# A change to a kernel

A Trainium2 kernel in raw Bass. Each change is traced through the code before it is run; then its result is given, and at the end why.

## The inputs

From the reference program:

~~~python
D_MODEL = 1024
BATCH = 1
SEQ = 256
DEPTH = 1
CTX_LEN = 256
GRID_W = 64
D_FOURIER = D_MODEL // 2
FOURIER_GROUPS = 4
FOURIER_GROUP_DIM = D_FOURIER // FOURIER_GROUPS
D_REC = D_MODEL - D_FOURIER
REC_HEADS = 4
REC_HEAD_DIM = D_REC // REC_HEADS
CHUNK = 64
SUB_CHUNK = 16
N_EXPERTS = 16
EC_CAPACITY_FACTOR = 2
D_EXPERT = 2816
NORM_EPS = 1e-6
D_IN = D_FOURIER + 5 * D_REC
N_ADA = 6
HEAD_DIM = 64
N_ATTN_HEADS = (D_MODEL // 2) // HEAD_DIM
ATTN_WIDTH = N_ATTN_HEADS * HEAD_DIM
MOBA_BLOCK = 256
MOBA_TOPK = 3
Q_CHUNK = 128
SGU_WIDTH = D_MODEL // 2
N_SGU_GROUPS = 8
SGU_GROUP_DIM = SGU_WIDTH // N_SGU_GROUPS
SGU_CHUNK = 128
D_FF = 4 * D_MODEL
N_MOD = 6
IN_WIDTH = 3 * ATTN_WIDTH + 2 * SGU_WIDTH + 2 * D_MODEL
EPS = 1e-6
_first_inputs = second_inputs
_narrow_inputs = second_inputs
DEPTH_3 = 2
N_ATT_HEADS = 8
ATT_WIDTH = N_ATT_HEADS * HEAD_DIM
N_CONV_GROUPS = 8
CONV_WIDTH = 512
MIX_WIDTH = ATT_WIDTH + CONV_WIDTH
IN_COLS = 4 * ATT_WIDTH + 4 * CONV_WIDTH
def setup_inputs(seed=0):
    out = dict(first_inputs(seed))
    for name, value in second_inputs(seed + 1).items():
        if name != "x":
            out[name + "_2"] = value
    for name, value in third_inputs(seed + 2).items():
        if name != "x":
            out[name + "_3"] = value
    return out
def setup_inputs(seed=0):
    import zlib
    import numpy as np
    out = dict(_drawn_inputs(seed))
    spreads = {}
    factors = {'ctx': 2.885,
     'c_ctx': 3.389,
     'g_mix': 4.074,
     'lb_logits': 3.625,
     'g_rec': 7.449,
     'g_ffn': 3.747,
     'b_ada_3': 8.0,
     'pre_norm_g_3': 7.95,
     'rel_bias_3': 8.0,
     'post_norm_g_3': 8.0}
    for name, (base, spread) in spreads.items():
        noise = np.random.default_rng([zlib.crc32(name.encode()), seed]).standard_normal(out[name].shape)
        drawn = base * np.exp(spread * noise) if base else spread * noise
        out[name] = jnp.asarray(drawn.astype(out[name].dtype))
    for name, factor in factors.items():
        out[name] = (out[name] * factor).astype(out[name].dtype)
    return out
~~~

## The kernel

This version passes the check below. Parts that the changes do not touch are left out, as marked.

~~~python
from contextlib import ExitStack
import numpy as np
import concourse.bass as bass
from concourse import mybir
F32 = mybir.dt.float32
F32R = mybir.dt.float32r
I32 = mybir.dt.int32
ALU = mybir.AluOpType
ACT = mybir.ActivationFunctionType
AX_X = mybir.AxisListType.X
P = 128
T = 256
NT = T // P
D = 1024
KD = D // P
EPS = 1e-6
HEADS = 4
EXPERTS = 16
SLOTS = 2 * T // EXPERTS
F_EXP = 2816
CG = 4
FJ = F_EXP // CG
FC = F_EXP // P
# ... lines 24 to 27 left out
WCOL = 384
UNIT = KD * WCOL
RING = 4
HI = 4
ADA_PASS = 3072
ADA_J = ADA_PASS // CG
EXP_UNITS = 24
LEVELS = 8
# ... lines 36 to 46 left out
CCOL = {}
_at = 0
for _n, _k in CONSTS:
    CCOL[_n] = (_at, _k)
    _at += _k
NCONST = _at
def constants():
    out = np.zeros((P, NCONST), np.float32)
    def put(name, a):
        at, k = CCOL[name]
        out[:, at:at + k] = np.asarray(a).reshape(P, k)
    i = np.arange(P)
    t = np.arange(T)
    put("ident", np.eye(P))
    put("ones", np.ones((P, P)))
    ang = 2 * np.pi * (np.outer(i, i) % P) / P
    put("dft_feat", np.concatenate([np.cos(ang), np.sin(ang)], 1))
# ... lines 64 to 67 left out
    put("causal", np.where(t[None, :] <= t[:, None], 0.0, NEG).reshape(NT, P, T).transpose(1, 0, 2))
    put("tri", (i[:, None] <= i[None, :]).astype(np.float32))
    put("slots", np.broadcast_to(np.arange(1, SLOTS + 1), (P, SLOTS)))
    lv = np.zeros((P, LEVELS, P))
    for n in range(LEVELS - 1):
# ... lines 73 to 75 left out
    lv[:, LEVELS - 1] = np.eye(P)
    put("levels", lv)
    off = np.arange(-(T - 1), T)
    n = np.abs(off)
    large = 8 + (np.log(np.maximum(n, 1).astype(np.float32) / np.float32(8)) / np.float32(np.log(128.0))
                 * np.float32(8)).astype(np.int32)
    bucket = np.where(off > 0, 16, 0) + np.where(n < 8, n, np.minimum(large, 15))
    count = sum(((n <= w // 2) & (n % d == 0)).astype(int) for w, d in ((128, 1), (512, 4), (2048, 16)))
    offsets = np.zeros((33, 512), np.float32)
# ... lines 85 to 96 stand in the diff
TAIL = 1
PAIRS = ATT // 2
IN3_ORDER = (0, 1, 2, 3, 4, 5, 6, 8, 9, 7, 10)
OUT3_ORDER = (0, 1, 2, 4, 5, 6, 7, 3)
UCOL = T + 2
class Plan:
    def __init__(self):
        self.n = 0
        self.ready = {}
        self.fill = [0] * SLOTS_ALL
        self.last = [None] * SLOTS_ALL
        self.before = {}
        self.where = {}
        self.used = {}
        self.counts = {"unit_used": 0, "ada_used": 0}
        self.turn = 0
# ... lines 113 to 115 left out
    def unit(self, dmas=1, by="unit_used", at=None):
        u = self.n
        self.n += 1
        if at is None:
            at = CYCLE[self.turn % RING]
            self.turn += 1
        self.where[u], self.before[u], self.last[at] = at, self.last[at], u
        self.fill[at] += 16 * dmas
        self.ready[u] = self.fill[at]
        self.counts[by] += 1
        self.used[u] = by, self.counts[by]
        return u
# ... lines 128 to 139 left out
    def dense(self, cols, kinds, turned=(), after=lambda i: None, flips=(), spare=(), order=None, pieces_of=None):
# ... lines 141 to 149 left out
        for n, k, inside in [pieces[i] for i in order or range(len(pieces))]:
# ... lines 151 to 166 left out
            if len(units) == 1:
                for it, bank in zip(items[1:], spare):
# ... lines 169 to 185 left out
def build(nc, inp, scratch, out):
    plan = Plan()
    ada = [[plan.unit() for _ in range(KD)]]
    ada.append([])
    def ada_after(i):
        if i < KD:
            ada[1].append(plan.unit())
# ... lines 193 to 203 stand in the diff
    for c0 in range(0, D, WCOL):
        w = min(WCOL, D - c0)
        u = plan.unit(2)
        ns = range(c0 // P, (c0 + w) // P)
        proj2.append(dict(u=u, c0=c0, w=w, items=[
            plan.block(u, n == ns[-1] and s == 1, n=n, col=n * P - c0, src=s) for s in (0, 1) for n in ns]))
    out2 = plan.dense(D, lambda n: ["merged"])
    ff1 = plan.dense(FF, lambda n: ["lat"], spare=(6, 7))
    ff2 = []
    for c0 in range(0, D, WCOL):
        w = min(WCOL, D - c0)
        us = []
        for _ in range(FF // D):
            us.append(plan.unit())
            if len(ada[5]) < KD:
                ada[5].append(plan.unit())
        ns = range(c0 // P, (c0 + w) // P)
        at = []
        for u in us:
            at.append([])
            for n in ns:
                if u == us[-1]:
                    it = plan.block(u, n == ns[-1], n=n, col=n * P - c0)
                    at[-1].append((it, plan.split(u, n * P - c0, w, it["done"])))
                else:
                    at[-1].append((None, plan.split(u, n * P - c0, w, plan.step(u, n == ns[-1]))))
        ff2.append(dict(us=us, c0=c0, w=w, at=at, items=[it for it, _ in at[-1]]))
    in3, out3 = [], []
    for _ in range(LAYERS3):
        in3.append(plan.dense(FF, lambda n: ["lat"], flips=[(FLIP_AT, "v")], spare=(6, 7), order=IN3_ORDER))
        out3.append(plan.dense(D, lambda n: ["cat"]))
    starts = {"in1": in1[0]["items"][0]["s"], "out1": out1[0]["items"][0]["s"], "in2": in2[0]["items"][0]["s"],
              "out2": out2[0]["items"][0]["s"], "ff1": ff1[0]["items"][0]["s"], "end": len(plan.splits)}
    ctx = ExitStack()
    with ctx:
        sems = {}
        def S(name):
            if name not in sems:
                sems[name] = ctx.enter_context(nc.semaphore(name))
            return sems[name]
        w_ready = [S(f"w_ready{i}") for i in range(SLOTS_ALL)]
        def sb(name, shape, dt=F32):
# ... lines 246 to 249 left out
        with nc.sbuf_tensor("w_hi_raw", [P, HI * KD * P], F32) as w_raw_t:
            w_raw = w_raw_t[:]
# ... lines 252 to 254 left out
        const = sb("const", [P, NCONST])
# ... lines 256 to 260 left out
        rs = sb("rs", [P, HEADS * T])
# ... lines 262 to 265 left out
        tail = sb("tail", [P, 776 + 1024])
# ... lines 267 to 276 left out
        u_lo = arena_parts("u_lo", 6 * 1024, KD * UCOL)
        arena = sb("arena", [P, 26 * 1024 + 64])
        ps = ctx.enter_context(nc.psum_tensor("ps", [P, 8, 512], F32))
        def ar(at, *shape):
            n = 1
            for s in shape:
                n *= s
            a = arena[:, at:at + n]
            if len(shape) == 2:
                a = a.rearrange("p (a b) -> p a b", a=shape[0])
            if len(shape) == 3:
                a = a.rearrange("p (a b c) -> p a b c", a=shape[0], b=shape[1])
            return a
        def C(name):
            at, k = CCOL[name]
            return const[:, at:at + k]
        ident, ones = C("ident"), C("ones")
        def V(name, n=0, k=1):
            return vec[:, VCOL[name] + n:VCOL[name] + n + k]
        K1 = 1024
        SQ = ar(0, KD, T)
# ... lines 298 to 305 left out
        U = ar(18 * K1, HEADS, T)
        Q = ar(19 * K1, HEADS, T)
        VT = ar(20 * K1, NT, 512)
        VC = ar(21 * K1, NT, 512)
        SG = ar(22 * K1, HEADS, T)
# ... lines 311 to 314 left out
        DFT = ar(2 * K1, NT, HEADS, T)
        QG = ar(0, 8, T)
        AT = ar(6 * K1, NT, HEADS, T)
        KT = ar(8 * K1, NT, 8, P)
        S0 = ar(14 * K1, 8, P)
        ROOTS = ar(0, NT * HEADS, P)
# ... lines 321 to 341 stand in the diff
        RELB = ar(22 * K1 + 512, ATT, P // ATT)
        OFFS = ar(25 * K1 + 512, 512)
# ... lines 344 to 350 stand in the diff
        UA = ar(9 * K1, 4, T)
        VS = ar(10 * K1, NT, 512)
        GA = ar(11 * K1, KD, T)
        GB = ar(13 * K1, KD, T)
# ... lines 355 to 383 left out
        R = rs[:, 0:UCOL]
        R_FIRST = rs[:, 512:512 + T]
        SUM2 = rs[:, 768:768 + T]
# ... lines 387 to 389 left out
        def slot(u, *shape, of=None):
            n = 1
            for s in shape:
                n *= s
            a = SLOT[plan.where[u]][:, 0:n] if of is None else of[:, plan.where[u], 0:n]
            if len(shape) == 2:
                return a.rearrange("p (a b) -> p a b", a=shape[0])
# ... lines 397 to 408 stand in the diff
            def load(u, dst, src):
                if plan.before[u] is not None:
                    name, n = plan.used[plan.before[u]]
                    sp.wait_ge(S(name), n)
                sp.dma_start(dst, src).then_inc(w_ready[plan.where[u]], 16)
            def load_ada(p, which=range(KD)):
                w, h = [(inp["w_ada"][0], 0), (inp["w_ada"][0], 1), (inp["w_ada_2"][0], 0),
                        (inp["w_ada_2"][0], 1), (inp["w_ada_3"][0], 0), (inp["w_ada_3"][1], 0)][p]
                for kc in which:
                    u = ada[p][kc]
                    load(u, slot(u, ADA_PASS), w[kc * P:(kc + 1) * P, h * ADA_PASS:(h + 1) * ADA_PASS])
# ... lines 420 to 424 left out
            sp.dma_start(X[:], inp["xT"]).then_inc(S("x_in"), 16)
            sp.dma_start(vec[:], inp["vec"]).then_inc(S("vec_in"), 16)
            sp.dma_start(const[:, 0:2 * P], inp["const"][:, 0:2 * P]).then_inc(S("small_in"), 16)
            sp.dma_start(CTX, inp["ctxT"]).then_inc(S("x_in"), 16)
            sp.dma_start(REL[0:33, :], inp["rel"]).then_inc(S("rel_in"), 16)
            sp.dma_start(OFFS[0:33, :], inp["offsets"]).then_inc(S("rel_in"), 16)
            load_ada(0)
            def after_in1(i):
                if i < KD:
                    load_ada(1, [i])
                if i == 2:
                    sp.dma_start(const[:, 2 * P:], inp["const"][:, 2 * P:]).then_inc(S("const_in"), 16)
                    sp.dma_start(WF, inp["w_fourier"][0].rearrange("g c d -> c g d")).then_inc(S("late_in"), 16)
                    sp.dma_start(WR[:], inp["w_router"][0].rearrange("(k p) e -> p k e", p=P)).then_inc(S("late_in"), 16)
            load_dense(in1, inp["w_in"][0], after_in1)
            for p in (2, 3):
                load_ada(p)
            load_dense(out1, inp["w_out"][0])
# ... lines 443 to 445 left out
            def load_expert(i):
                e, k = divmod(i, EXP_UNITS)
                if k < 16:
                    load(exp0 + i, slot(exp0 + i, F_EXP), (gate if k < 8 else up)[e, :, k % 8, :])
                else:
                    c0 = 3 * (k - 16)
                    c1 = min(c0 + 3, FC)
                    load(exp0 + i, slot(exp0 + i, (c1 - c0) * D), down[e, :, c0 * D:c1 * D])
# ... lines 454 to 471 stand in the diff
            sp.wait_ge(S(used_by[0]), used_by[1])
            view = inp["w_in_2"][0].rearrange("(k p) n -> p k n", p=P)
            for it in first["items"]:
                c = it["col"]
                sp.dma_start(slot(first["u"], KD, first["w"])[:, :, c:c + P],
                             view[:, :, first["c0"] + c:first["c0"] + c + P]).then_inc(S(plan.splits[it["s"]]["landed"]), 16)
# ... lines 478 to 486 left out
            v = inp["w_ff2_2"][0].rearrange("(b k p) n -> b p k n", b=FF // D, p=P)
            for i, g in enumerate(ff2):
                for b, u in enumerate(g["us"]):
                    load(u, slot(u, KD, g["w"]), v[b, :, :, g["c0"]:g["c0"] + g["w"]])
                    load_ada(5, range(KD)[4 * i + b:4 * i + b + 1])
# ... lines 492 to 494 left out
            for c in range(0, KD, 2):
                sp.wait_ge(S("x_final"), c + 2)
                sp.dma_start(out[:, c:c + 2, :], X[:, c:c + 2, :]).then_inc(S("stored"), 16)
            sp.wait_ge(S("stored"), 16 * KD // 2)
        @block.tensor
        def _(pe):
            def unit_ready(u):
                pe.wait_ge(w_ready[plan.where[u]], plan.ready[u])
            def count(ins, name):
                ins.then_inc(S(name), 1)
            def ada_unit(p, kc):
                u = ada[p][kc]
                unit_ready(u)
                if kc == 0 and p > 0:
                    pe.wait_ge(S("rows_out"), p)
                for i in range(2):
                    for j in range(CG):
                        at = ADA_J * j + ADA_J // 2 * i
                        m = pe.matmul(ps[32 * j:32 * j + 32, 6 + i, 0:ADA_J // 2], conds[:, kc, :],
                                      slot(u, ADA_PASS)[:, at:at + ADA_J // 2], start=(kc == 0),
                                      stop=(kc == KD - 1), skip_group_check=True)
                count(m, "unit_used")
            def turn(p):
                pe.wait_ge(S("rows_out"), p + 1)
                if p > 0:
                    pe.wait_ge(S("mod_ready"), p)
# ... lines 521 to 610 left out
            def raised_dense(units, two):
                def each(k, i):
# ... lines 613 to 640 left out
            pe.wait_ge(S("mod_ready"), 1)
# ... lines 642 to 649 left out
            def fill(k):
                for _ in range(k):
                    if todo:
                        p, kc = todo.pop(0)
# ... lines 654 to 684 left out
            for n in range(LEVELS):
                if n >= 1:
                    pe.wait_ge(S("qk_ready"), n)
                    pe.wait_ge(S("level_out"), n)
                base = 2 * ((n + 1) % 2)
                if n < LEVELS - 1:
                    mm = 1 << n
                    for t in range(NT):
                        for h in range(HEADS):
# ... lines 694 to 699 left out
                else:
                    for h in range(HEADS):
# ... lines 702 to 705 left out
                count(m, "level")
                if 2 <= n < 6:
# ... lines 708 to 711 left out
                    for g in range(4):
                        m = pe.transpose(ps[:, 5, P * g:P * g + P],
                                         KGC[:, 4 * (i % 2) + g, P * (i // 2):P * (i // 2) + P], ident)
                    count(m, "kt")
                if n >= 6:
# ... lines 717 to 724 left out
                    count(m, "s0")
                fill(2 if n < LEVELS - 1 else 0)
            pe.wait_ge(S("level_out"), LEVELS + 1)
            pe.wait_ge(S("s0_out"), 2)
            for h in range(HEADS):
                for t in range(NT):
# ... lines 731 to 750 stand in the diff
                for t in range(NT):
                    m = pe.matmul(ps[:, 4 + t, 0:16], H[:, k, P * t:P * t + P], WR[:, k, :],
                                  start=(k == 0), stop=(k == KD - 1))
            count(m, "logits")
            for t in range(NT):
                for k in range(KD):
                    m = pe.transpose(ps[:, 2 * t + k // 4, P * (k % 4):P * (k % 4) + P], H[:, k, P * t:P * t + P], ident)
            count(m, "h_turned")
            pe.wait_ge(S("aff"), 1)
# ... lines 760 to 766 stand in the diff
                m = pe.transpose(ps[:, 5, 16 * t:16 * t + 16], POS[0:16, P * t:P * t + P], ident[0:16, 0:16])
            count(m, "pos_turned")
            ada_unit(4, 6)
            pe.wait_ge(S("sel"), 1)
            pe.wait_ge(S("h_tok"), 4)
            for c in range(KD):
                for t in range(NT):
                    m = pe.matmul(ps[:, 3, SLOTS * c:SLOTS * c + SLOTS], HTOK[:, t, P * c:P * c + P], SEL[:, t, 0, :],
# ... lines 775 to 810 stand in the diff
                    s = plan.where[exp0 + k]
                    pe.wait_ge(w_ready[s], e * (16 * EXP_UNITS // SLOTS_ALL) + plan.ready[exp0 + k])
                    for i in range(2):
                        for j in range(CG):
                            at = FJ * j + FJ // 2 * i
                            m = pe.matmul(ps[32 * j:32 * j + 32, 2 * (k // 8) + i, 0:FJ // 2], XCUR[:, k % 8, :],
                                          SLOT[s][:, at:at + FJ // 2], start=(k % 8 == 0), stop=(k % 8 == 7),
                                          skip_group_check=True)
                    count(m, "unit_used")
                    each(k)
                pe.wait_ge(S("hid_t"), e + 1)
                pe.wait_ge(S("acc_done"), e + 1)
                for k in range(16, EXP_UNITS):
                    s = plan.where[exp0 + k]
                    pe.wait_ge(w_ready[s], e * (16 * EXP_UNITS // SLOTS_ALL) + plan.ready[exp0 + k])
                    c0 = 3 * (k - 16)
                    for c in range(c0, min(c0 + 3, FC)):
                        for j in range(CG):
                            at = D * (c - c0) + T * j
# ... lines 830 to 835 stand in the diff
                    for j in range(CG):
                        m = pe.matmul(ps[:, 4 + j, T * i:T * i + T], YE[32 * j:32 * j + 32, P * i:P * i + P],
                                      PGCUR[32 * j:32 * j + 32, :], start=True, stop=True)
# ... lines 839 to 846 stand in the diff
                for _ in range(QKV):
                    next(rest)
                def scores(c):
                    n = heads_done[0] + 2 * c
# ... lines 851 to 858 left out
                    count(m, "scores")
                def turn_probs(h):
# ... lines 861 to 864 left out
                    for kt in range(NT):
                        for t in range(NT):
                            m = pe.transpose(ps[:, 6, T * kt + P * t:T * kt + P * t + P],
                                             SC[:, n % 2, T * t + P * kt:T * t + P * kt + P], ident)
                    count(m, "pt")
                def values(c):
# ... lines 871 to 876 left out
                    for kt in range(NT):
                        for i in range(2):
                            m = pe.matmul(ps[64 * i:64 * i + 64, 7, 0:T], VA[:, kt, P * c + 64 * i:P * c + 64 * i + 64],
                                          PT[:, i, T * kt:T * kt + T], start=(kt == 0), stop=(kt == 1),
                                          skip_group_check=True)
                    count(m, "ao")
                def blocks(k):
                    for _ in range(k):
# ... lines 885 to 946 left out
        def _(act):
            made = {}
            def link(ins, name):
                made[name] = made.get(name, 0) + 1
                ins.then_inc(S(name), 1)
                act.wait_ge(S(name), made[name])
            def mark(ins, name):
                made[name] = made.get(name, 0) + 1
                ins.then_inc(S(name), 1)
# ... lines 956 to 962 left out
            def high_parts(end, group_end="end"):
                while split_next[0] < min(end, starts[group_end]):
# ... lines 965 to 968 left out
                    else:
                        act.wait_ge(w_ready[plan.where[c["u"]]], plan.ready[c["u"]])
                    if s >= HI:
                        act.wait_ge(S(plan.splits[s - HI]["done"][0]), plan.splits[s - HI]["done"][1])
# ... lines 973 to 985 left out
            def evacuate_scaled(it, dst, func=ACT.Identity, scale=1.0):
# ... lines 987 to 989 left out
                at = T if scale == 1.0 else T + 1
# ... lines 991 to 1042 left out
            def bias_row(h):
                r = P // ATT
                act.dma_start(scratch[h:h + 1, 0:P * 512].rearrange("a (r c j) -> (a r) c j", r=r, j=512)[:, :, 0:511],
                              BROW[r * h:r * h + r, 0:511].unsqueeze(1).broadcast_to([r, ATT, 511])).then_inc(S("bias_stored"), 16)
# ... lines 1047 to 1069 left out
            act.wait_ge(S("dft_feat"), 1)
            mark(act.activation(ar(2 * K1, 4, 512), ps[:, 0:4, :], ACT.Copy), "dft_out")
            act.wait_ge(S("dft_tok"), 1)
            mark(act.activation(Z, ps[:, 0:4, 0:T], ACT.Copy), "z_out")
            act.wait_ge(S("fourier"), 1)
            mark(act.activation(CAT[:, 0:HEADS, :], ps[:, 0:4, 0:T], ACT.Copy), "fourier_out")
            for i in range(4):
                act.wait_ge(S("kt"), i + 1)
                k = 4 * (i % 2)
                mark(act.activation(KT[:, i // 2, k:k + 4, :], ps[:, 5, :].rearrange("p (g d) -> p g d", g=4),
                                    ACT.Copy), "kt_out")
                if i == 0:
                    rows_out(2)
            for i in range(2):
                act.wait_ge(S("s0"), i + 1)
                mark(act.activation(S0[:, 4 * i:4 * i + 4, :], ps[:, 5, :].rearrange("p (g d) -> p g d", g=4),
                                    ACT.Copy), "s0_out")
# ... lines 1087 to 1089 left out
            high_parts(starts["out1"] + 3)
            act.preload_act_table(ACT.Sqrt)
            act.wait_ge(S("o_mean"), 1)
            mark(act.activation(rs[:, 0:NT * HEADS], rs[:, 0:NT * HEADS], ACT.Sqrt), "o_rooted")
            for g in out1:
                for it in g["items"]:
                    high_parts(it["s"] + HI, group[0])
                    act.wait_ge(S("evacuated"), it["b"] + 1)
                    mark(act.activation(SQ[:, it["n"], :], X[:, it["n"], :], ACT.Square), "x_squared")
# ... lines 1099 to 1101 left out
            for t in range(NT):
                mark(act.activation(AFF[:, t, :], AFF[:, t, :], ACT.Exp, bias=small[:, 40 + t:41 + t],
                                    accum_out=small[:, 42 + t:43 + t]), "aff_exp")
            act.wait_ge(S("h_turned"), 1)
            for t in range(NT):
                for i in range(2):
                    mark(act.activation(HTOK[:, t, 512 * i:512 * i + 512], ps[:, 2 * t + i, :], ACT.Copy), "h_tok")
# ... lines 1109 to 1132 stand in the diff
            result(EXPERTS - 1)
            high_parts(starts["in2"] + 3)
            for c in range(KD):
                raise_x(S_IN2, c, "x_new", c + 1)
            act.preload_act_table(ACT.Sqrt)
# ... lines 1138 to 1141 left out
            def flip_out(it):
                act.wait_ge(S(it["done"][0]), it["done"][1])
                mark(act.activation({"v": VA, "vs": VS}[it["flip"]][:, it["t"], :], ps[:, it["bank"], :], ACT.Copy),
# ... lines 1145 to 1175 left out
            def softmax_exp(rest, units, between=lambda h: None):
# ... lines 1177 to 1195 left out
                for c in range(PAIRS):
                    more = c + 1 < PAIRS
# ... lines 1198 to 1234 left out
            for t in range(NT):
                at = T - 1 - P * t
# ... lines 1237 to 1285 left out
        def _(dve):
            made = {}
            def link(ins, name="dve_step"):
                made[name] = made.get(name, 0) + 1
                ins.then_inc(S(name), 1)
                dve.wait_ge(S(name), made[name])
            def waits(name, n):
                dve.wait_ge(S(name), n)
# ... lines 1294 to 1297 left out
            def low_parts(end, group_end=None):
                while split_next[0] < min(end, starts[group_end or group[0]]):
                    s = split_next[0]
                    c = plan.splits[s]
                    at = slice(c["col"], c["col"] + P)
# ... lines 1303 to 1366 left out
            def mark(ins, name):
                made[name] = made.get(name, 0) + 1
                ins.then_inc(S(name), 1)
# ... lines 1370 to 1485 left out
            def level_out(n, level):
                waits("level", n + 1)
                base = 2 * (n % 2)
                if level < LEVELS:
                    mask = C("levels")[:, P * level:P * level + P].bitcast(I32)
                    for t in range(NT):
                        link(dve.copy_predicated(AT[:, t, :, P * t:P * t + P],
                                                 mask.unsqueeze(1).broadcast_to([P, HEADS, P]),
                                                 ps[:, base + t, :].rearrange("p (h x) -> p h x", h=HEADS)),
                             "dve_step" if t == 0 else "level_out")
                else:
                    for d in range(2):
                        link(dve.tensor_copy(AT[:, d, :, P * (1 - d):P * (1 - d) + P],
                                             ps[:, base + d, :].rearrange("p (h x) -> p h x", h=HEADS)),
# ... lines 1500 to 1502 left out
            for n in range(LEVELS):
                level_out(n, LEVELS - 1 if n == 0 else n - 1)
                waits("level", n + 2)
# ... lines 1506 to 1510 left out
                for a, side in ((KG, 0), (QG, 1)) if n < LEVELS - 1 else ((QG, 1),):
                    for d in range(2):
# ... lines 1513 to 1515 left out
                        link(tt(v, v, tot.unsqueeze(2).broadcast_to([P, 2 * nb, m]), ALU.mult),
                             "qk_ready" if a is QG and d == 1 else "dve_step")
                if n < LEVELS - 1:
# ... lines 1519 to 1521 left out
                if n in (5, 7):
                    mod_in(n // 2)
            level_out(LEVELS, LEVELS)
            waits("fourier_out", 1)
# ... lines 1526 to 1535 stand in the diff
            waits("o_rooted", 1)
            link(dve.reciprocal(root, root))
            full = [P, NT * HEADS, P]
            link(tt(ROOTS, ident.unsqueeze(1).broadcast_to(full), root.unsqueeze(2).broadcast_to(full), ALU.mult),
# ... lines 1540 to 1546 stand in the diff
            residual(out1, mod[:, 0, 16:24])
            rms(X, V("g_ffn", 0, 8), mod[:, 1, 8:16])
            waits("logits", 1)
            waits("modulated", 3 * KD)
            link(dve.tensor_copy(AFF, ps[:, 4:6, 0:16]), "logits_read")
            link(dve.tensor_reduce(small[:, 38:40], AFF, AX_X, ALU.max))
# ... lines 1553 to 1556 left out
            for t in range(NT):
                link(ts(AFF[:, t, :], AFF[:, t, :], small[:, 38 + t:39 + t], None, ALU.mult),
                     "dve_step" if t == 0 else "aff")
            waits("aff_turned", 1)
            work, mask, pos, one = WORK[0:16, :], MASK[0:16, :], POS[0:16, :], ONE[0:16, :]
            link(dve.tensor_copy(work, ps[0:16, 5, 0:T]))
            for _ in range(SLOTS // 8):
# ... lines 1564 to 1567 left out
            link(tt(pos, pos, mask, ALU.mult), "pos")
            waits("pos_turned", 1)
            link(dve.tensor_copy(POST, ps[:, 5, 0:32].rearrange("p (t e) -> p t e", t=NT)))
            for t in range(NT):
                link(tt(SEL[:, t, :, :], POST[:, t, :].unsqueeze(2).broadcast_to([P, EXPERTS, SLOTS]),
# ... lines 1573 to 1582 stand in the diff
                waits("unit_used", e * EXP_UNITS + (pe0 + 16))
                tt(HID.rearrange("p (i f) -> p i f", i=2), SIL, ps[:, 2:4, 0:FJ // 2], ALU.mult).then_inc(S("hid_done"), 1)
                waits("hid_done", e + 2)
                dve.transpose(HIDT, HID.rearrange("p (q c) -> p c q", c=FC)).then_inc(S("hid_t"), 1)
                waits("scattered", e + 2)
                tt(moe, moe, ps[:, 4:8, :], ALU.add).then_inc(S("acc_done"), 1)
                waits("acc_done", e + 2)
            group[0] = "out2"
            for c in range(KD):
                link(stt(X[:, c, :], MOE[:, c, :], mod[:, 1, 16 + c:17 + c], X[:, c, :], ALU.mult, ALU.add))
            link(dve.memset(rs[:, T:UCOL], 1.0))
# ... lines 1594 to 1597 left out
            waits("sil", EXPERTS)
            waits("unit_used", pe0 + EXPERTS * EXP_UNITS - EXP_UNITS + 16)
            link(tt(HID.rearrange("p (i f) -> p i f", i=2), SIL, ps[:, 2:4, 0:FJ // 2], ALU.mult), "hid_last")
            dve.transpose(HIDT, HID.rearrange("p (q c) -> p c q", c=FC)).then_inc(S("hid_t"), 1)
            waits("unit_used", pe0 + EXPERTS * EXP_UNITS - 5)
            raised_shift(mod[:, 2, 0:8])
            low_parts(starts["in2"] + 2)
            waits("scattered", EXPERTS + 1)
# ... lines 1606 to 1615 left out
            for c in range(1, KD):
                if c > 1:
                    waits("sum1", made["sum1"])
                mark(tt(SQ[:, 0, :], SQ[:, 0, :], SQ[:, c, :], ALU.add), "sum1")
# ... lines 1620 to 1634 left out
            def softmax(units, bias, ao_out, between=lambda h: None, gain=None):
# ... lines 1636 to 1672 left out
                for c in range(PAIRS):
                    more = c + 1 < PAIRS
# ... lines 1675 to 1750 left out
            for l in range(LAYERS3):
# ... lines 1752 to 1806 left out
                for i in range(KD + 3):
                    if i < KD:
                        mark(tt(MIX3[:, i, :], MIX3[:, i, :], rs[:, 0:T], ALU.mult), "mixed")
# ... lines 1810 to 1818 left out
        def _(pool):
            made = {}
            def link(ins, name="pool_step"):
                made[name] = made.get(name, 0) + 1
                ins.then_inc(S(name), 1)
                pool.wait_ge(S(name), made[name])
# ... lines 1825 to 1832 left out
            for n in range(LEVELS):
# ... lines 1834 to 1836 left out
                for d in range(2):
                    v = KGC[:, 4 * d:4 * d + 4, :].rearrange("p g (b two m) -> p (g b) two m", two=2, m=m)[:, :, d, :]
                    tot = pair[:, 2 * nb * d:2 * nb * d + 2 * nb, 1 - d]
                    link(pool.tensor_tensor(v, v, tot.unsqueeze(2).broadcast_to([P, 2 * nb, m]), ALU.mult),
                         "kgc_ready" if n == LEVELS - 1 and d == 1 else "pool_step")
                if n < LEVELS - 1:
                    o = nxt[n % 2][:, 0:4 * nb]
# ... lines 1844 to 1861 stand in the diff
    import concourse.bacc as _bacc
    from concourse.bass_utils import run_bass_kernel_spmd as _run
    a = {k: np.asarray(v) for k, v in inputs.items()}
    def feature_major(x):
        return np.ascontiguousarray(x.reshape(T, KD, P).transpose(2, 1, 0))
    names = {n: n for n, _ in VECTORS}
    vec = np.concatenate([a[n].reshape(-1, P).T for n in names], 1)
    const, offsets = constants()
    arrays = {
        "xT": feature_major(a["x"]), "ctxT": feature_major(a["ctx"]),
        "vec": np.ascontiguousarray(vec), "const": const, "offsets": offsets,
        "rel": np.concatenate([a["rel_bias_3"], np.ones((1, ATT), np.float32)], 0),
        "w_sgu": np.ascontiguousarray(a["w_sgu_2"][0].transpose(2, 0, 1)),
        "g_sgu": np.ascontiguousarray(np.broadcast_to(a["g_sgu_2"], (P, 512))),
# ... lines 1876 to 1883 left out
    inp = {n: nc.dram_tensor("in_" + n, v.shape, mybir.dt.from_np(v.dtype), kind="ExternalInput").ap()
# ... lines 1885 to 1889 left out
    return np.ascontiguousarray(r.results[0]["out_xT"].transpose(2, 1, 0).reshape(1, T, D))
~~~

## The check

Each version is built for the chip and then run in the instruction-level simulator with its race detector on. The run must end, and the outputs must be finite and agree with the reference within bounds. A version can fail by a data race, a semaphore race, a deadlock, NaN or inf, wrong values, a read of memory that it has not written, or a refusal by the build. The simulator fills memory that was never written with NaN and refuses most reads of bytes that still belong to an earlier tile.

## Change 1, to the kernel above

~~~diff
--- before.py
+++ after.py
@@ -85,12 +85,9 @@
     offsets[bucket, np.arange(off.size)] = 1.0
     offsets[32, :off.size] = np.where(count > 0, np.log(np.maximum(count, 1)), NEG)
     return out, offsets
-SLOTS_ALL = 8
+SLOTS_ALL = 12
 CYCLE = (2, 3, 1, 0)
-EXP_CYCLE = (6, 7, 4) + CYCLE + (5,)
 BROW_AT = 4
-GATHER_BANK = (5, 7)
-GATES_BANK = (6, 4)
 QKV = 10
 FLIP_AT = 13
 FIRST_HEAD = 6
@@ -193,11 +190,15 @@
     in1 = plan.dense(3072, lambda n: ["lat", "ctx"] if 8 <= n < 20 else ["lat"], [(8, 12)], ada_after)
     assert len(ada[1]) == KD
     ada += [[plan.unit() for _ in range(KD)] for _ in range(2)]
+    spare = CYCLE[(plan.turn + 3) % RING]
+    ada += [[plan.unit(at=spare)], []]
     out1 = plan.dense(D, lambda n: ["cat"])
-    ada += [[plan.unit() for _ in range(KD)], []]
+    o0, o1, o2 = [plan.where[g["u"]] for g in out1]
+    ada[4] += [plan.unit(at=s) for s in (spare, o0, o1, o2, spare, o0, o1)]
+    exp_cycle = (11, 7, 9, 8, 10, 6, 4, 5, o2, spare, o0, o1)
     exp0, pe0 = plan.n, plan.counts["unit_used"]
     for i in range(EXPERTS * EXP_UNITS):
-        plan.unit(at=EXP_CYCLE[i % SLOTS_ALL])
+        plan.unit(at=exp_cycle[i % SLOTS_ALL])
     assert EXP_UNITS % SLOTS_ALL == 0
     in2 = plan.dense(4608, lambda n: ["lat"], flips=[(FLIP_AT, "v"), (21, "vs")], spare=(6, 7), pieces_of="in2_first")
     proj2 = []
@@ -321,21 +322,25 @@
         CAT = ar(4 * K1, KD, T)
         Z = ar(18 * K1, HEADS, T)
         WF = ar(24 * K1 + 512, HEADS, P)
-        HTOK = ar(2 * K1, NT, D)
-        XS = ar(8 * K1, KD, EXPERTS * SLOTS)
-        PG = ar(16 * K1, NT, EXPERTS, CG * SLOTS)
-        SEL = ar(1 * K1, NT, EXPERTS, SLOTS)
-        PGT = ar(12 * K1, EXPERTS, T)
-        SIL = ar(16 * K1, 2, FJ // 2)
-        HID = ar(17 * K1, FJ)
-        HIDT = ar(18 * K1, FC, SLOTS)
-        YE = ar(19 * K1, 256)
-        XCUR = ar(0, KD, SLOTS)
-        PGCUR = ar(19 * K1 + 512, T)
+        def over(name, at, *shape):
+            n = shape[0] if len(shape) == 1 else shape[0] * shape[1]
+            a = const[:, CCOL[name][0] + at:CCOL[name][0] + at + n]
+            return a if len(shape) == 1 else a.rearrange("p (a b) -> p a b", a=shape[0])
+        HTOK = ar(0, NT, D)
         MOE = ar(2 * K1, KD, T)
-        WORK = ar(256, T)
-        MASK = ar(512, T)
-        POS = ar(768, T)
+        SEL = ar(7 * K1, NT, EXPERTS, SLOTS)
+        XCUR = over("dft_feat", 0, KD, SLOTS)
+        PGCUR = over("dft_feat", 256, T)
+        HIDT = over("dft_feat", 512, FC, SLOTS)
+        WORK = over("levels", 0, T)
+        MASK = over("levels", 256, T)
+        POS = over("levels", 512, T)
+        PGRAW = over("levels", 768, NT, CG * SLOTS)
+        SIL = tail[:, 0:FJ].rearrange("p (a b) -> p a b", a=2)
+        HID = tail[:, FJ:2 * FJ]
+        YE = tail[:, 2 * FJ:2 * FJ + 256]
+        SELCUR = rs[:, 832:832 + NT * SLOTS].rearrange("p (t s) -> p t s", t=NT)
+        AFFCUR = rs[:, 896:896 + NT]
         AFF = rs[:, 512:544].rearrange("p (t e) -> p t e", t=NT)
         POST = rs[:, 544:576].rearrange("p (t e) -> p t e", t=NT)
         ONE = rs[:, 576:832]
@@ -344,7 +349,7 @@
         REL = ar(22 * K1, ATT)
         BROW = ar(25 * K1, 512)
         SLOT = [ring[:, i, :] for i in range(RING)] + \
-            [w_raw[:, 0:UNIT], ar(4 * K1, UNIT), ar(20 * K1, UNIT), ar(23 * K1, UNIT)]
+            [w_raw[:, 0:UNIT]] + [ar(i * K1, UNIT) for i in (4, 20, 23, 8, 11, 14, 17)]
         QA2 = ar(2 * K1, 4, T)
         KA2 = ar(3 * K1, 4, T)
         VA = ar(23 * K1 + 8, NT, 512)
@@ -397,12 +402,6 @@
             if len(shape) == 3:
                 return a.rearrange("p (a b c) -> p a b c", a=shape[0], b=shape[1])
             return a
-        def gate_selection(eng, t):
-            full = [P, EXPERTS, CG, SLOTS]
-            eng.tensor_tensor(PG[:, t, :, :].rearrange("p e (j s) -> p e j s", j=CG),
-                              SEL[:, t, :, :].unsqueeze(2).broadcast_to(full),
-                              AFF[:, t, :].unsqueeze(2).unsqueeze(3).broadcast_to(full),
-                              ALU.mult).then_inc(S(f"gated{t}"), 1)
         block = ctx.enter_context(nc.Block())
         @block.sync
         def _(sp):
@@ -454,18 +453,28 @@
             def used(u):
                 name, n = plan.used[u]
                 sp.wait_ge(S(name), n)
+            sp.wait_ge(S("kt"), 4)
+            load_expert(0)
             load_ada(4, range(1))
+            sp.wait_ge(S("level"), LEVELS + 1)
+            load_expert(2)
+            sp.wait_ge(S("qk_ready"), LEVELS)
             sp.wait_ge(S("bias_stored"), 16 * ATT)
+            load_expert(1)
+            sp.wait_ge(S("s0"), 2)
+            load_expert(3)
+            sp.wait_ge(S("o_done"), HEADS)
+            load_expert(4)
+            load_ada(4, range(1, 2))
             sp.wait_ge(S("x_split"), 3 * KD)
-            load_expert(0)
-            load_expert(1)
-            load_ada(4, range(1, 3))
+            load_expert(5)
+            load_ada(4, range(2, 4))
             used(out1[-1]["u"])
-            load_expert(2)
-            load_ada(4, range(3, KD))
+            load_expert(6)
+            load_ada(4, range(4, KD))
             sp.wait_ge(S("h_turned"), 1)
             load_expert(7)
-            for i in [3, 4, 5, 6] + list(range(8, EXPERTS * EXP_UNITS)):
+            for i in range(8, EXPERTS * EXP_UNITS):
                 load_expert(i)
             first = in2[0]
             used_by = plan.used[plan.before[first["u"]]]
@@ -731,20 +740,21 @@
                     pe.matmul(ps[:, h, 0:T], VT[:, t, P * h:P * h + P], AT[:, t, h, :], start=(t == 0), stop=False)
                 for d in range(2):
                     m = pe.matmul(ps[:, h, 0:T], S0[:, 4 * d + h, :], QG[:, 4 * d + h, :], start=False, stop=(d == 1))
-            count(m, "o_done")
-            pe.wait_ge(S("o_squared"), 1)
-            for t in range(NT):
-                for h in range(HEADS):
+                count(m, "o_done")
+            for h in range(HEADS):
+                pe.wait_ge(S("o_squared"), h + 1)
+                for t in range(NT):
                     m = pe.matmul(ps[:, 5, HEADS * t + h:HEADS * t + h + 1], SQ[:, h, P * t:P * t + P], ones[:, 0:1],
                                   start=True, stop=True)
             count(m, "o_summed")
+            ada_unit(4, 0)
             pe.wait_ge(S("o_diagonal"), 1)
             for t in range(NT):
-                m = pe.matmul(ps[:, 6 + t, :], ones, ROOTS[:, HEADS * t:HEADS * t + HEADS, :], start=True, stop=True)
+                m = pe.matmul(ps[:, 4 + t, :], ones, ROOTS[:, HEADS * t:HEADS * t + HEADS, :], start=True, stop=True)
             count(m, "o_spread")
             dense(out1)
             column_sums(False)
-            for kc in range(3):
+            for kc in range(1, 4):
                 ada_unit(4, kc)
             for k in range(KD):
                 pe.wait_ge(S("modulated"), 2 * KD + k + 1)
@@ -760,7 +770,7 @@
             for t in range(NT):
                 m = pe.transpose(ps[0:16, 5, P * t:P * t + P], AFF[:, t, :], ident)
             count(m, "aff_turned")
-            for kc in range(3, 6):
+            for kc in range(4, 6):
                 ada_unit(4, kc)
             pe.wait_ge(S("pos"), 1)
             for t in range(NT):
@@ -775,36 +785,26 @@
                                   start=(t == 0), stop=(t == NT - 1))
             count(m, "x_first")
             ada_unit(4, 7)
-            def gather(c):
-                if c >= 2:
-                    pe.wait_ge(S("xs_out"), c - 1)
+            def turn_gates(e):
+                pe.wait_ge(S("pg_raw"), e + 1)
                 for t in range(NT):
-                    m = pe.matmul(ps[:, GATHER_BANK[c % 2], :], HTOK[:, t, P * c:P * c + P], SEL[:, t, :, :],
-                                  start=(t == 0), stop=(t == NT - 1))
-                count(m, "xs")
-            def turn_gates(g):
-                if g == 0:
+                    m = pe.transpose(ps[:, 6, P * t:P * t + P], PGRAW[:, t, :], ident)
+                count(m, "gates")
+            def gather(e, c):
+                if c == 0:
+                    pe.wait_ge(S("sel_cur"), e + 1)
+                for i in (c, c + 1):
                     for t in range(NT):
-                        pe.wait_ge(S(f"gated{t}"), 1)
-                if g == 1:
-                    pe.wait_ge(S("mod_ready"), 5)
-                if g >= 2:
-                    pe.wait_ge(S("pgt_out"), g - 1)
-                for i in range(2):
-                    for t in range(NT):
-                        m = pe.transpose(ps[:, GATES_BANK[g % 2], T * i + P * t:T * i + P * t + P],
-                                         PG[:, t, 2 * g + i, :], ident)
-                count(m, "pgt")
+                        m = pe.matmul(ps[:, 5, SLOTS * i:SLOTS * i + SLOTS], HTOK[:, t, P * i:P * i + P], SELCUR[:, t, :],
+                                      start=(t == 0), stop=(t == NT - 1))
+                if c == KD - 2:
+                    count(m, "gathered")
             def beside_first(k):
-                if k < 16 and k % 2 == 0:
-                    gather(k // 2)
                 if k == 0:
                     turn(4)
-                if k in (1, 3, 5, 7, 9, 11, 13):
-                    turn_gates(k // 2)
-                if k == 14:
-                    turn_gates(7)
-            def expert(e, each=lambda k: None):
+                if k == 8:
+                    pe.wait_ge(S("mod_ready"), 5)
+            def expert(e, each=lambda k: None, more=True):
                 pe.wait_ge(S("xcur"), e + 1)
                 pe.wait_ge(S("hid_done"), e + 1)
                 for k in range(16):
@@ -830,6 +830,12 @@
                             m = pe.matmul(ps[32 * j:32 * j + 32, 4, 0:T], HIDT[:, c, :], SLOT[s][:, at:at + T],
                                           start=(c == 0), stop=(c == FC - 1), skip_group_check=True)
                     count(m, "unit_used")
+                    if k == 16:
+                        turn_gates(e)
+                    if more and 17 <= k < 17 + KD // 2:
+                        gather(e, 2 * (k - 17))
+                if more:
+                    pe.wait_ge(S("xcur"), e + 2)
                 pe.wait_ge(S("ye"), e + 1)
                 pe.wait_ge(S("pgcur"), e + 1)
                 for i in range(2):
@@ -839,8 +845,9 @@
                 count(m, "scattered")
             pe.sem_inc(S("scattered"), 1)
             expert(0, beside_first)
-            with pe.Fori(1, EXPERTS) as e:
+            with pe.Fori(1, EXPERTS - 1) as e:
                 expert(e)
+            expert(EXPERTS - 1, more=False)
             rest = raised_dense(in2, True)
             heads_done = [0]
             def attention(rest, units, QA, KA):
@@ -1109,24 +1116,29 @@
             act.wait_ge(S("x_first"), 1)
             mark(act.activation(XCUR, ps[:, 3, 0:KD * SLOTS].rearrange("p (k s) -> p k s", k=KD), ACT.Copy), "xcur")
             rows_out(4)
-            for i in range(KD):
-                act.wait_ge(S("xs"), i + 1)
-                mark(act.activation(XS[:, i, :], ps[:, GATHER_BANK[i % 2], :], ACT.Copy), "xs_out")
-                act.wait_ge(S("pgt"), i + 1)
-                mark(act.activation(PGT[:, 2 * i:2 * i + 2, :],
-                                    ps[:, GATES_BANK[i % 2], :].rearrange("p (e t) -> p e t", e=2), ACT.Copy), "pgt_out")
             def gate(e):
                 act.wait_ge(S("unit_used"), e * EXP_UNITS + (pe0 + 8))
                 act.wait_ge(S("hid_done"), e + 1)
                 act.activation(SIL, ps[:, 0:2, 0:FJ // 2], ACT.Silu).then_inc(S("sil"), 1)
+            def gates_out(e):
+                act.wait_ge(S("gates"), e + 1)
+                act.wait_ge(S("scattered"), e + 1)
+                act.activation(PGCUR, ps[:, 6, 0:T], ACT.Copy).then_inc(S("pgcur"), 1)
+            def gathered_out(e):
+                act.wait_ge(S("gathered"), e + 1)
+                act.activation(XCUR, ps[:, 5, 0:KD * SLOTS].rearrange("p (k s) -> p k s", k=KD),
+                               ACT.Copy).then_inc(S("xcur"), 1)
             def result(e):
                 act.wait_ge(S("unit_used"), e * EXP_UNITS + (pe0 + EXP_UNITS))
                 act.wait_ge(S("scattered"), e + 1)
                 act.activation(YE, ps[:, 4, 0:T], ACT.Copy).then_inc(S("ye"), 1)
             with act.Fori(0, EXPERTS - 1) as e:
                 gate(e)
+                gates_out(e)
+                gathered_out(e)
                 result(e)
             gate(EXPERTS - 1)
+            gates_out(EXPERTS - 1)
             group[0] = "out2"
             act.wait_ge(S("unit_used"), pe0 + EXPERTS * EXP_UNITS - 5)
             high_parts(starts["in2"] + 1)
@@ -1526,10 +1538,11 @@
             split(CAT, 0, HEADS)
             group[0] = "in2"
             low_parts(starts["out1"] + 3)
-            waits("o_done", 1)
             O = ar(K1, HEADS, T)
-            link(dve.tensor_copy(O, ps[:, 0:4, 0:T]))
-            link(tt(SQ[:, 0:4, :], O, O, ALU.mult), "o_squared")
+            for h in range(HEADS):
+                waits("o_done", h + 1)
+                link(dve.tensor_copy(O[:, h, :], ps[:, h, 0:T]))
+                link(tt(SQ[:, h, :], O[:, h, :], O[:, h, :], ALU.mult), "o_squared")
             waits("o_summed", 1)
             root = rs[:, 0:NT * HEADS]
             link(ts(root, ps[:, 5, 0:NT * HEADS], 1.0 / P, EPS, ALU.mult, ALU.add), "o_mean")
@@ -1540,7 +1553,7 @@
                  "o_diagonal")
             waits("o_spread", 1)
             o = O.rearrange("p h (t x) -> p t h x", t=NT)
-            link(tt(o, o, ps[:, 6:8, :].rearrange("p t (h x) -> p t h x", h=HEADS), ALU.mult))
+            link(tt(o, o, ps[:, 4:6, :].rearrange("p t (h x) -> p t h x", h=HEADS), ALU.mult))
             for h in range(HEADS):
                 link(stt(CAT[:, HEADS + h, :], O[:, h, :], V("g_rec", h), SG[:, h, :], ALU.mult, ALU.mult))
                 split(CAT, HEADS + h)
@@ -1573,10 +1586,8 @@
                         C("slots").unsqueeze(1).broadcast_to([P, EXPERTS, SLOTS]), ALU.is_equal),
                      "dve_step" if t == 0 else "sel")
             dve.sem_inc(S("hid_done"), 1)
-            gate_selection(dve, 0)
+            link(dve.memset(MOE, 0.0), "acc_done")
             mod_in(4)
-            waits("xs", KD)
-            link(dve.memset(MOE, 0.0), "acc_done")
             moe = MOE.rearrange("p (j i) t -> p j (i t)", j=CG)
             with dve.Fori(0, EXPERTS - 1) as e:
                 waits("sil", e + 1)
@@ -1844,18 +1855,27 @@
                     link(pool.tensor_tensor(o, pair[:, :, 0], pair[:, :, 1], ALU.mult))
                     cur = o
             pool.wait_ge(S("sel"), 1)
-            gate_selection(pool, 1)
-            pool.wait_ge(S("xs_out"), KD)
-            xs = XS.rearrange("p k (e s) -> p k e s", e=EXPERTS)
-            pool.wait_ge(S("pgt_out"), EXPERTS // 2)
-            xs = xs[:, :, 1:, :]
-            with pool.Fori(0, EXPERTS - 1) as e:
-                pool.wait_ge(S("scattered"), e + 1)
-                pool.tensor_copy(PGCUR, PGT[:, e, :]).then_inc(S("pgcur"), 1)
-                pool.wait_ge(S("unit_used"), e * EXP_UNITS + (pe0 + 16))
-                pool.tensor_copy(XCUR, xs[:, :, e, :]).then_inc(S("xcur"), 1)
-            pool.wait_ge(S("scattered"), EXPERTS)
-            pool.tensor_copy(PGCUR, PGT[:, EXPERTS - 1, :]).then_inc(S("pgcur"), 1)
+            later = SEL[:, :, 1:, :]
+            full = [P, NT, CG, SLOTS]
+            def gates_of(e):
+                pool.tensor_copy(AFFCUR, AFF[:, :, e]).then_inc(S("aff_cur"), 1)
+                pool.wait_ge(S("aff_cur"), e + 1)
+                pool.tensor_tensor(PGRAW.rearrange("p t (j s) -> p t j s", j=CG),
+                                   SELCUR.unsqueeze(2).broadcast_to(full),
+                                   AFFCUR.unsqueeze(2).unsqueeze(3).broadcast_to(full),
+                                   ALU.mult).then_inc(S("pg_raw"), 1)
+                pool.wait_ge(S("pg_raw"), e + 1)
+            link(pool.tensor_copy(SELCUR, SEL[:, :, 0, :]))
+            gates_of(0)
+            pool.tensor_copy(SELCUR, later[:, :, 0, :]).then_inc(S("sel_cur"), 1)
+            with pool.Fori(1, EXPERTS - 1) as e:
+                pool.wait_ge(S("gates"), e)
+                pool.wait_ge(S("gathered"), e)
+                gates_of(e)
+                pool.tensor_copy(SELCUR, later[:, :, e, :]).then_inc(S("sel_cur"), 1)
+            pool.wait_ge(S("gates"), EXPERTS - 1)
+            pool.wait_ge(S("sel_cur"), EXPERTS - 1)
+            gates_of(EXPERTS - 1)
             pool.wait_ge(S("evacuated"), out_by(in3[0], 0))
             link(pool.memset(ZP, 0.0), "zp_zero")
 def kernel(**inputs):
~~~

### Trace

1. Hunks in diff order.
- Constants: `SLOTS_ALL` 8 to 12; `EXP_CYCLE` and the bank tuples go.
- Plan: `ada[4]` is placed at `spare, spare, o0, o1, o2, spare, o0, o1`; new 12-long `exp_cycle`.
- Buffers: `HTOK`, `SEL` move in the arena; `XCUR`, `PGCUR`, `HIDT`, `WORK`, `MASK`, `POS`, `PGRAW` lie over `const`; `SIL`, `HID`, `YE` in `tail`; `SELCUR`, `AFFCUR` in `rs`. Four new 3K-word slots.
- `gate_selection` goes.
- SP: expert loads 0 to 7 come earlier under new waits.
- PE: `o_done` and `o_squared` per head, `ada_unit(4, 0)` before `out1`, `o_spread` to banks 4 and 5, per-expert `turn_gates` (bank 6) and `gather` (bank 5).
- ACT: `gates_out`, `gathered_out` replace the bulk copies.
- DVE: per-head squares, earlier `MOE` memset.
- Pool: `gates_of` and the `SELCUR` loop.

2. Arena. UNIT is 8*384 = 3072 words. Slots 5 to 11 occupy 4K-7K, 20K-23K, 23K-26K, 8K-11K, 11K-14K, 14K-17K, 17K-20K. `HTOK` is 0-2K, `MOE` 2K-4K, `SEL` 2*16*32 = 1024 words at 7K-8K. No overlap among these.

3. Other overlays. `tail` has 1800 columns: 704 + 704 + 256 = 1664 fits. `SELCUR` is 832-896 and `AFFCUR` 896-898 of 1024 in `rs`, clear of `AFF` (512-544), `POST` (544-576) and `ONE` (576-832). `levels` is 1024 wide and `PGRAW` ends at 768+256 = 1024. `XCUR` exactly fills the 256 columns of `dft_feat`; `PGCUR` and `HIDT` run to column 1216, into constants whose order is left out. Masks in `levels` are read by DVE in `level_out`, before DVE itself writes `WORK` and before Pool passes `sel`. Other users of `tail`, and writers of `R_FIRST` and `SUM2`, are left out.

4. Ring counts. 24 units over 12 slots is 2 per slot, 32 per expert, and the wait adds `e * (16 * EXP_UNITS // SLOTS_ALL)` = 32e. It agrees. Is the `unit_used` order kept? The plan creates `ada[4][0]`, then `out1`, then `ada[4][1..7]`, then experts; PE runs kc 0, `dense(out1)`, 1-3, 4-5, 6, 7, experts. Same order. `plan.turn` loses 8 steps, 0 modulo RING, so `in2` starts on the same ring slot as before, which is `spare`.

5. Does the constant `-5` still free `w_raw`? Slot 4 is index 6 of `exp_cycle`, so its last unit is k = 18. The count `EXPERTS * EXP_UNITS - 5` is reached when k = 18 is done. Slots 6 to 11 end at k = 17 or before. It holds.

6. Early loads against live data.
- Expert unit 0 fills 17K-20K over `U`, `Q` and `Z`, after `kt` 4. ACT takes `fourier_out` before any `kt_out`, and the `kt` transposes share bank 5, so they step with ACT; the waits between them are left out.
- Unit 2 (11K-14K) waits `level` 9.
- Unit 1 (23K-26K) waits `bias_stored`, which covers `BROW` and with it `OFFS`.
- Unit 3 (8K-11K) covers `KT` and waits `s0` 2, which PE reaches after the matmuls that read `KT`.
- Unit 4 (14K-17K) covers `S0` and waits `o_done` 4.
- Unit 5 (20K-23K) keeps the old `x_split` wait, unit 6 the old `used(out1[-1]["u"])`, unit 7 `h_turned`.
The remaining residents of 10K-18K are left out. Every printed resident is covered.

7. Can SP and PE block each other? `ada_unit(4, 0)` needs its load (after the last `ada[3]` unit, `kt` 4 and expert unit 0) and `rows_out` 4. DVE runs `mod_in(3)` at n = 7, inside the level loop, so pass 3 is called for before this point; the ACT line itself is left out. `ada[4][1]` reuses `spare` after `ada_unit(4, 0)`; `ada[4][2]` and `[3]` wait for the `out1` units, which need none of them. `ada[4][4..7]` wait for `out1[2]` and kc 1, 2, 3, all earlier on PE. No cycle among printed waits.

8. Per-head squares. `QG` is 0-2K, `O` is 1K-2K and `SQ[:, h]` starts at 256h. Does DVE overwrite `QG` while PE works on head h+1? After `o_done` h+1, DVE writes `O[:, h]`, which is `QG[:, 4 + h]`, and `SQ[:, h]`, which is `QG[:, h]`. Head h alone reads those two rows as `QG[:, 4 * d + h]`; later heads read other rows. DVE reads bank h while PE writes bank h+1, and the Trainium skill's PSUM page reports different banks clean. The last `o_squared` wait, 4, is met by four increments.

9. `o_spread` into banks 4 and 5: DVE read the sums of bank 5 before it signals `o_diagonal`. Banks 6 and 7 now hold the pass-4 accumulation across `out1` and `column_sums`. `dense` names 6 and 7 only as `spare`, which `out1` does not pass; `column_sums` banks are left out.

10. Pool loop. Start: `SELCUR` = expert 0, `gates_of(0)`, then `SELCUR` = `later[0]` = expert 1 with `sel_cur` 1. Trip e = 1 waits `gates` 1 and `gathered` 1, multiplies expert 1's selection by `AFF[:, :, 1]`, then loads expert 2, `sel_cur` 2. Trip 14 leaves expert 15, `sel_cur` 15. The tail waits `gates` 15 and `sel_cur` 15 and runs `gates_of(15)`. Are Pool's own reads after writes fenced? `aff_cur` e+1 and `pg_raw` e+1 are waited; `gathered` e implies PE passed `sel_cur` e. All operands are SBUF, so legal for GpSimd.

11. PE and ACT, expert 0: k = 8 waits `mod_ready` 5; k = 16 transposes into bank 6 after `pg_raw` 1; k = 17 to 20 gather chunks 0-7 into bank 5, expert 1's rows. Each column group closes (t = 0, 1) before the next starts, so the bit-clearing of `first_mm` costs nothing. ACT copies bank 6 to `PGCUR` after `scattered` 1 (met by `sem_inc`), then bank 5 to `XCUR`. May `XCUR` still be read? `gathered` follows k = 15 on PE, and the Trainium skill's TensorE page states that matmuls complete in program order.

12. End of each expert. PE waits `xcur` e+2, `ye` and `pgcur` before scatter overwrites banks 4-7, so every reader is through. Before the next k = 16 it waits `acc_done` e+1, which follows DVE's read of those banks. Middle trip e = 7: `xcur` 9, `pgcur` 8, `scattered` 8 on ACT, all produced by trips up to 7. Last: expert 14 waits `xcur` 16 = 1 + 15; expert 15 has `more=False`, and ACT runs `gate` and `gates_out` for it. Counts close, and ACT's order gate, gates_out, gathered_out, result matches PE's.

13. Removed waits. `waits("xs", KD)` guarded `HTOK` under `MOE`; they no longer overlap. `MOE` is cleared after `sel`, hence after `h_turned`. `AFF` is now read until `gates_of(15)`; the last scatter needs `pgcur` 16, hence `pg_raw` 16, so DVE work after `scattered` 17 is safe. DVE writes to that part of `rs` before then would sit in left-out lines; the printed memset touches only columns 256-257.

14. No printed line shows a fault. The riskiest new accesses are the early DMA fills of 8K-20K, closed for the named buffers by `kt`, `level`, `s0` and `o_done`, and the `HIDT` overlay on constants out of sight. The forecast is that the version passes, with some doubt left on the hidden residents.

Verdict before the run: it passes the check (chance of passing: 72 in 100).

### Result

The version failed with a data race.

~~~text
RaceCondition: Single-core race (core 0)
WRITE(u_lo) without proper synchronization with prior op WRITE(arena) that updates w_ready5 to 512, but this WRITE only waited on w_ready5 >= 496. The prior op is SDMA packets on HWDGE queue of SP (qSPDynamicHW) engines 0,1,2,3,4,5,6,7,8,9,10,11,12,13,14,15 (#440 on engine 0).
Prior Instruction I-921 :  SP DMACopy wait:S[unit_used]>=420 out=[dt.float32@arena_set+4096:[[26688, 128], [1, 3072]]] in=[dt.float32@in_w_exp_down_set+43262976:[[22528, 128], [1, 3072]]] queue=qSPDynamicHW mode=Copy oob_is_err=True cce_op=AluOpType.bypass single_packet=False ant_dge_precooked=True  update:S[w_ready5]+=16
Current Instruction I-11593 : DVE TensorTensor wait:S[dve_step]>=111 out=[dt.float32r@u_lo_set+256:[[2064, 128], [258, 8], [1, 2]]] in=[dt.float32@shx_set:[[16, 128], [1, 16]], dt.float32@u_hi_set+256:[[2064, 128], [258, 8], [1, 2]]] op=AluOpType.subtract  update:S[dve_step]++1
~~~

## Trying a fix

The prior write is SP's load of 3072 words at arena 4096, slot 5; the current write is DVE's in `raised_shift`, columns 256-257 of each 258-word row of `u_lo`, which starts at 6144. Rows 0 to 2 fall below 7168. The old cycle gave slot 5 k = 23 last, one chunk of 1024 words ending at 5120. `exp_cycle` puts 5 at index 7, so its last unit is k = 19, three chunks. The prior's `unit_used` 420 is `pe0 + 368`, so `pe0` is 52. DVE waits for `pe0 + 384 - 5` = 431, k = 18; that proves only `w_ready5` 496, and 512 belongs to k = 19. DVE must wait for 432, which also covers PE's reads. Reordering the cycle would shift other loads. ACT's `- 5` guards `w_raw`, slot 4, whose last unit is k = 18, so it stays.

~~~diff
--- before.py
+++ after.py
@@ -1611,5 +1611,5 @@
             link(tt(HID.rearrange("p (i f) -> p i f", i=2), SIL, ps[:, 2:4, 0:FJ // 2], ALU.mult), "hid_last")
             dve.transpose(HIDT, HID.rearrange("p (q c) -> p c q", c=FC)).then_inc(S("hid_t"), 1)
-            waits("unit_used", pe0 + EXPERTS * EXP_UNITS - 5)
+            waits("unit_used", pe0 + EXPERTS * EXP_UNITS - 4)
             raised_shift(mod[:, 2, 0:8])
             low_parts(starts["in2"] + 2)
~~~

Count 432 follows PE's wait for `w_ready5` 512 and its last slot 5 matmul. Slot 8, under the end of `u_lo`, finishes at k = 15, and `SEL` is last read before `pg_raw` 16, which PE awaits at k = 16. PE needs nothing further from DVE to finish k = 19, so no deadlock arises. The remaining risk is a later race in left-out lines that this one hid. Chance of passing: 86 in 100.

The patched version passed the check.

The run confirms the wait: at 432 the last fill of slot 5 is proven, and no later race showed; the patched version was not run on a chip. It cures the fault and keeps the whole new slot order. It gives up the overlap of k = 19 with `raised_shift`; whether `low_parts(starts["in2"] + 2)` needs the longer wait rests on left-out lines. That ACT's `- 5` guards only `w_raw` also rests partly on left-out lines.

## Why change 1 failed

The rule: DVE may write `u_lo` only after a count that covers, for every slot that shares words with it, the last fill that reaches those words and PE's reads of them. Before the change, with k = 23 short, the last fill of slot 5 that reached `u_lo` was k = 15, counted at `pe0 + 376`; the `- 5` wait, at `pe0 + 379`, covered it.

A chip could be harmed by the missing order: the Trainium skill's architecture page calls unsynchronised access to the same memory a real hazard, and either the weights or `u_lo` can be overwritten (not run).

The trace in hindsight. The forecast before the first run was wrong. Step 5 is where it failed: it tested `-5` only for `w_raw` and then wrote "Slots 6 to 11 end at k = 17 or before". That statement is true, but slot 5 was skipped. Reading index 7 of `(11, 7, 9, 8, 10, 6, 4, 5, o2, spare, o0, o1)` gives k = 7 and 19, past the 18 that the count proves.

Step 2 was also incomplete: it compared slots with `HTOK`, `MOE` and `SEL`, and never placed the printed `u_lo` at 6K in the arena, though `raised_shift` stands right after the `- 5` wait. The width of the last unit, `c1 = min(c0 + 3, FC)`, would have shown that the old order depended on k = 23 being short.

Step 14 therefore ranked the early fills and the `HIDT` overlay as the risk. Its sentence "No printed line shows a fault" is false: the `u_lo` line, the slot list, `exp_cycle` and the `- 5` wait are all printed. Step 1 holds a smaller error with no part in the failure: it says that expert loads 0 to 7 come earlier under new waits, but load 7 still waits for `h_turned`, as before. The trace named no second fault, and the patched version passed with that one wait moved.

To carry over. When a change permutes a cyclic slot order, find for every slot that shares words with a later buffer the last unit whose words reach that buffer, and compare its count with the fixed count that the writer of those words waits for.
